# A change to a kernel

A Trainium2 kernel in raw Bass. Each change is traced through the code before it is run; then its result is given, and at the end why.

## The inputs

From the reference program:

~~~python
D_MODEL = 2048
BATCH = 1
SEQ = 256
DEPTH = 2
HEAD_DIM = 128
ATTN_WIDTH = D_MODEL // 2
N_Q_HEADS = ATTN_WIDTH // HEAD_DIM
N_KV_HEADS = max(1, N_Q_HEADS // 4)
GQA_GROUP = N_Q_HEADS // N_KV_HEADS
KV_WIDTH = N_KV_HEADS * HEAD_DIM
WINDOW = 128
BLOCK = 128
GMLP_WIDTH = D_MODEL - ATTN_WIDTH
GMLP_HEAD_DIM = 128
N_GMLP_HEADS = GMLP_WIDTH // GMLP_HEAD_DIM
CHUNK = 128
IN_WIDTH = ATTN_WIDTH + 2 * KV_WIDTH + 2 * GMLP_WIDTH
D_FF = 5632
CONV_WIDTH = 3
ROPE_THETA = 10000.0
EPS = 1e-6
MASK_VALUE = -1e30
DEPTH_2 = 1
ATTN_HEAD_DIM = 64
D_ATTN = D_MODEL // 2
N_ATTN_HEADS = D_ATTN // ATTN_HEAD_DIM
ROT_DIM = ATTN_HEAD_DIM // 4
ROPE_THETA_2 = 500000.0
DILATED_PATTERNS = ((128, 1), (512, 4), (2048, 16))
ATTN_BLOCK = 128
SSM_HEAD_DIM = 64
D_SSM = D_MODEL // 2
N_SSM_HEADS = D_SSM // SSM_HEAD_DIM
SSM_GROUPS = 4
SSM_STATE = 128
CONV_WIDTH_2 = 4
SSD_CHUNK = 128
D_CONV = D_SSM + 2 * SSM_GROUPS * SSM_STATE
DT_MIN = 1e-3
DT_MAX = 1e-1
D_MIX = D_ATTN + D_SSM
def setup_inputs(seed=0):
    out = dict(first_inputs(seed))
    for name, value in second_inputs(seed + 1).items():
        if name != "x":
            out[name + "_2"] = value
    return out
def setup_inputs(seed=0):
    import zlib
    import numpy as np
    out = dict(_drawn_inputs(seed))
    spreads = {}
    factors = {'q_norm_g': 7.435,
     'k_norm_g': 7.569,
     'sink': 8.0,
     'sgu_ln_g': 8.0,
     'sgu_ln_b': 8.0,
     'b_s': 6.525,
     'attn_out_g': 4.281,
     'sgu_out_g': 4.956,
     'norm2_g': 4.859,
     'conv_b': 8.0,
     'g_mix_2': 3.328,
     'g_q_2': 8.0,
     'g_k_2': 8.0,
     'g_attn_out_2': 6.392,
     'conv_b_2': 4.388,
     'd_skip_2': 18.049,
     'g_ssm_out_2': 6.296,
     'g_cross_2': 8.0,
     'g_mem_2': 8.0,
     'g_cq_2': 8.0,
     'g_ck_2': 8.0,
     'g_mlp_2': 12.584}
    for name, (base, spread) in spreads.items():
        noise = np.random.default_rng([zlib.crc32(name.encode()), seed]).standard_normal(out[name].shape)
        drawn = base * np.exp(spread * noise) if base else spread * noise
        out[name] = jnp.asarray(drawn.astype(out[name].dtype))
    for name, factor in factors.items():
        out[name] = (out[name] * factor).astype(out[name].dtype)
    return out
~~~

## The kernel

This version passes the check below. Parts that the changes do not touch are left out, as marked.

~~~python
import math
from contextlib import ExitStack, contextmanager
import numpy as np
import concourse.bass as bass
from concourse import mybir
F32 = mybir.dt.float32
F32R = mybir.dt.float32r
I32 = mybir.dt.int32
ALU = mybir.AluOpType
ACT = mybir.ActivationFunctionType
AX_X = mybir.AxisListType.X
P = 128
T = 256
TB = T // P
D = 2048
KC = D // P
LAYERS = 2
EPS = 1e-6
MASKED = -1e30
PIECE = KC * P
# ... lines 21 to 25 left out
FF1 = 5632
BLOCKS1 = FF1 // 512
# ... lines 28 to 34 left out
UP1, DOWN = 8, 4
UP2 = 4
LAYER_PIECES = IN1 + KC + BLOCKS1 * (UP1 + DOWN)
P_IN, P_OUT, P_FF = 0, IN1, IN1 + KC
P_IN2 = LAYERS * LAYER_PIECES
P_OUT2 = P_IN2 + IN2
P_KV = P_OUT2 + KC
P_CQ = P_KV + CROSS_HEADS
P_CV = P_CQ + CROSS_HEADS
# ... lines 44 to 51 stand in the diff
K_ONES, K_ID, K_ROT, K_LOGC, K_TRI = 0, 128, 256, 384, 896
K_SEL, K_SEL2 = 1280, 1311
NK = 1373
# ... lines 55 to 59 left out
NORMS = 5
SQUARED, SUMMED = 8, 6
PREPS = 3 * KC
W_IN2 = LAYERS * IN1
# ... lines 64 to 66 left out
W_END = W_CV + CROSS_HEADS
LAYER_SUMS = 8 + 4 * BLOCKS1
S_OUT2 = LAYERS * LAYER_SUMS + 1
# ... lines 70 to 77 stand in the diff
        place = {"at": nc.sbuf_base + (-nc.sbuf_base) % 32}
        def at(name, shape, dt, offset):
            return nc.alloc_sbuf_tensor_at(name, [P, *shape], dt, offset=offset)
        def fixed(name, shape, dt=F32):
            t = at(name, shape, dt, place["at"])
            place["at"] += -(-4 * int(np.prod(shape)) // 32) * 32
# ... lines 84 to 88 left out
        AA = place["at"]
# ... lines 90 to 92 left out
        h_hi = fixed("h_hi", [2, 4, T], F32R)
        h_lo = fixed("h_lo", [2, 4, T], F32R)
        AR = place["at"]
# ... lines 96 to 111 left out
        KB = 1024
        proj = arena
        actb_hi = at("actb_hi", [KC, T], F32R, AR)
        actb_lo = at("actb_lo", [KC, T], F32R, AR + 16 * KB)
        cst1 = at("consts1_sb", [NJ], F32, AR + 32 * KB)
        wst = at("w_s_sb", [8, P], F32, AR + 37 * KB)
        prm1 = at("params1_sb", [LAYERS * NP1 + KC], F32, AR + 41 * KB)
# ... lines 119 to 128 stand in the diff
        wdt_hi = at("wdt_hi", [KC * SSM_HEADS + 112], F32R, HA + 5 * KB)
        wdt_lo = at("wdt_lo", [KC * SSM_HEADS + 112], F32R, HA + 6 * KB + 512)
        x_sq = cs2[:].rearrange("p a t -> p (a t)")
# ... lines 132 to 137 stand in the diff
        rot_g = at("rot_gains", [2, P], F32, AR + 44 * KB + 512)
        cos_g = at("cos_gains", [2, T], F32, AR + 45 * KB + 512)
        qf2 = fixed("query_factors", [4, HEADS2 * TB])
        qf = qf2[:, :, 0:HEADS * TB]
        kf = at("key_factors", [4, KV_HEADS * T], F32, HA)
        k_sin = at("keys_sine", [KV_HEADS, T], F32, HA + 8 * KB)
# ... lines 144 to 172 left out
        ps = ctx.enter_context(nc.psum_tensor("ps", [P, 8, 512], F32))
# ... lines 174 to 184 left out
        def psb(a, n):
            return ps[:, a:a + n // 2, :].rearrange("p b (c t) -> p (b c) t", t=T)
# ... lines 187 to 194 left out
        w_ready = sem("w_ready")
        acc_done = sem("acc_done")
# ... lines 197 to 209 left out
        up_copied, up_turned, relu_squared = sem("up_copied"), sem("up_turned"), sem("relu_squared")
# ... lines 211 to 214 left out
        ms_ready = sem("ms_ready")
        root_ready = sem("root_ready")
        rows_ready = sem("rows_ready")
# ... lines 218 to 224 stand in the diff
        h_hi_done = sem("h_hi_done")
        h_split = sem("h_split")
        vT_ready, vt_copied = sem("vT_ready"), sem("vt_copied")
# ... lines 228 to 249 left out
        class Chain:
            def __init__(self, eng, semaphore):
                self.eng, self.sem, self.base, self.n = eng, semaphore, 0, 0
            def __call__(self, ins):
                self.n += 1
                ins.then_inc(self.sem, 1)
                self.eng.wait_ge(self.sem, self.base + self.n)
            @contextmanager
            def loop(self, count, per):
                base, n = self.base, self.n
                with self.eng.Fori(0, count) as i:
                    self.base, self.n = base + n + i * per, 0
                    yield i
                    assert self.n == per, (self.n, per)
                self.base, self.n = base, n + count * per
        block = ctx.enter_context(nc.Block())
        @block.sync
        def _(sp):
            x_parts = xT.rearrange("(c p) t -> p c t", p=P)
            half = PIECE // 2
            sp.dma_start(w_raw[:, 0, 0:half], weights[0, :, 0:half]).then_inc(half_in, 16)
            sp.dma_start(x_fm[:, 0:4], x_parts[:, 0:4]).then_inc(x_in[0], 16)
            sp.dma_start(w_raw[:, 0, half:], weights[0, :, half:]).then_inc(raw_in[0], 16)
            for j in range(1, 4):
                sp.dma_start(x_fm[:, 4 * j:4 * j + 4], x_parts[:, 4 * j:4 * j + 4]).then_inc(x_in[j], 16)
            sp.dma_start(w_raw[:, 1, 0:half], weights[1, :, 0:half]).then_inc(second_half_in, 16)
            sp.dma_start(w_raw[:, 1, half:], weights[1, :, half:]).then_inc(raw_in[1], 16)
            for s in range(2, W_SLOTS):
                sp.dma_start(w_raw[:, s], weights[s]).then_inc(raw_in[s], 16)
            with sp.Fori(1, PIECES // W_SLOTS) as i:
                for s in range(W_SLOTS):
                    piece = weights[sp.snap(W_SLOTS * i + s)]
                    sp.wait_ge(acc_done, W_SLOTS * i + (s + 1 - W_SLOTS))
                    sp.dma_start(w_raw[:, s], piece).then_inc(raw_in[s], 16)
            y = out.rearrange("(b p) d -> p b d", p=P)
            for j in range(DOWN):
                sp.wait_ge(added, S_END - DOWN + j + 1)
                cols = slice(512 * j, 512 * j + 512)
                sp.dma_start(y[:, :, cols], xs[:, :, cols]).then_inc(out_done, 16)
            sp.wait_ge(out_done, 16 * DOWN)
        @block.gpsimd
        def _(pool):
            pool.dma_start(prm1[:, 0:KC], params1[:, 0:KC]).then_inc(gains_in, 16)
            pool.wait_ge(x_in[3], 16)
            pool.dma_start(cst[:], consts).then_inc(ones_in, 16)
            pool.wait_ge(raw_in[3], 16)
            pool.dma_start(prm1[:, KC:], params1[:, KC:]).then_inc(prm_in, 16)
            pool.dma_start(cst1[:], consts1).then_inc(consts_in, 16)
            pool.dma_start(prm2[:, 0:NP2], params2).then_inc(consts_in, 16)
            G = nc.gpsimd
            def add_squares(squared, summed, i, src, norm=None):
                if i == 0:
                    if norm is not None:
                        pool.wait_ge(sums_ready, norm + 1)
                    G.tensor_tensor(sqa[:], src, src, ALU.mult).then_inc(x_squared, 1)
                    pool.wait_ge(x_squared, squared + 1)
                    return
                G.tensor_tensor(sqt[:], src, src, ALU.mult).then_inc(x_squared, 1)
                pool.wait_ge(x_squared, squared + (i + 1))
                G.tensor_tensor(sqa[:], sqa[:], sqt[:], ALU.add).then_inc(x_summed, 1)
# ... lines 310 to 312 left out
            for l in range(LAYERS):
# ... lines 314 to 316 left out
                pool.dma_start(wst[:], w_s[l]).then_inc(sgu_w_in, 16)
                pool.wait_ge(bias_cleared, 1)
                pool.dma_start(bst[0:8, :], b_s[l]).then_inc(sgu_w_in, 16)
# ... lines 320 to 324 left out
                for i in range(3):
# ... lines 326 to 328 left out
                    G.tensor_tensor(sqa[:], sqa[:] if i else proj[:, G1:G1 + 2],
                                    proj[:, G1 + 2 * i + 2:G1 + 2 * i + 4], ALU.add).then_inc(gates_summed, 1)
                pool.wait_ge(mean_ready, l + 1)
                for i in range(4):
                    pool.wait_ge(heads_copied, 2 * l + i // 2 + 1)
                    add_squares(SQ0, SU0, i, proj[:, Q1 + 2 * i:Q1 + 2 * i + 2])
# ... lines 335 to 340 stand in the diff
            pool.wait_ge(added, S_OUT2)
            pool.dma_start(pos_sb[:], positions.to_broadcast([P, T])).then_inc(positions_in, 16)
            pool.wait_ge(gains_ready, 2 * LAYERS + 2)
            pool.wait_ge(sums_ready, N0 + 2)
            for part, (c0, dst) in enumerate(((K2, sq_k2), (Q2, sq_q2))):
                G.tensor_tensor(dst[:], proj[:, c0:c0 + 8], over(cos_g2[:, 1 - part], 8), ALU.mult).then_inc(qk_cos, 1)
            for n in range(4):
                pool.wait_ge(heads_copied, LAYERS * 2 + n + 1)
                add_squares(SQ0, SU0, n, proj[:, Q2 + 2 * n:Q2 + 2 * n + 2], N0 - 1)
            pool.wait_ge(act_ready, KC + LAYERS * PREPS + KC)
# ... lines 351 to 359 left out
        def _(pe):
            mm = nc.tensor.matmul
            A_IN, B_IN = (act_hi, act_lo), (actb_hi, actb_lo)
            def wide(p, w, s, acts, ready=None, chunks=range(KC)):
# ... lines 364 to 378 left out
                if chunks[-1] == KC - 1:
                    last.then_inc(acc_done, 1)
            def opening(p, w, ready, sums=None, turn=None):
                for s in range(3):
                    if sums is not None and s == 0:
                        pe.wait_ge(added, sums - 1)
                    elif sums is not None and s == 2:
                        turn()
                    wide(p + s, w + s, s, A_IN, ready if s == 0 else None, range(8))
                for part in range(8, KC, 4):
                    for s in range(3):
                        wide(p + s, w + s, s, A_IN, ready if s == 0 else None, range(part, part + 4))
# ... lines 391 to 399 stand in the diff
                        hi, lo = w_hi[:, s, c * 512:(c + 1) * 512], w_lo[:, s, c * 512:(c + 1) * 512]
                        mm(o, a_hi, hi, start=first and c == 0, stop=False)
                        mm(o, a_lo, hi, start=False, stop=False)
                        end = mm(o, a_hi, lo, start=False, stop=last and c == 3)
                end.then_inc(acc_done, 1)
            def turned(bank, src, j):
                for c in range(4):
                    for b in range(TB):
                        end = nc.tensor.transpose(ps[:, bank + c // 2, c % 2 * T + b * P:c % 2 * T + (b + 1) * P],
                                                  src[:, b, j * 512 + c * P:j * 512 + (c + 1) * P], ident)
                return end
            def x_quarter(j, sums, ready):
                pe.wait_ge(added, sums)
                pe.wait_ge(act_ready, ready)
                turned(4 + 2 * (j % 2), xs, j).then_inc(x_turned, 1)
# ... lines 415 to 431 left out
            def per_head(n, o, sq, chunks, per_row=1, base=K_SEL):
                pe.wait_ge(squares_ready, n)
                for c in range(chunks):
                    row = c // per_row
# ... lines 436 to 475 left out
            for l in range(LAYERS):
                P0, N0, S0, A0, SU0 = l * LAYER_PIECES, l * NORMS + 1, l * 2, l * PREPS, l * SUMMED + 1
                W0, D0 = l * IN1, l * LAYER_SUMS + 1
# ... lines 479 to 584 left out
                O0, F0 = P0 + P_OUT, P0 + P_FF
                for j in range(4):
                    if j < 2:
                        pe.wait_ge(acc_free, W0 + 4 + IN1 - 2 + 2 * j)
                    else:
                        pe.wait_ge(added, D0 + j - 1)
# ... lines 591 to 594 left out
                for j in range(4):
                    pe.wait_ge(added, D0 + 3 + j)
# ... lines 597 to 599 left out
                    tokens(p, p % W_SLOTS, A_IN, 0, 2 * (j % 2), True, False)
                    if j == 0:
                        pe.wait_ge(act_ready, A0 + KC + 16)
                    elif j == 1:
                        pe.wait_ge(ms_ready, N0 + 5)
                        x_quarter(0, D0 + 5, A0 + 2 * KC)
                    else:
# ... lines 607 to 633 stand in the diff
                        if half == 0:
                            pe.wait_ge(act_ready, A0 + 2 * KC + 4 * q + 4)
# ... lines 636 to 648 stand in the diff
                    pe.wait_ge(added, D2 + j - 1)
                    tokens(P0 + LAYER_PIECES - DOWN + j, j, (h_hi[:, 0], h_lo[:, 0]), 0, 2 * (j % 2))
                    if j:
                        x_quarter(j - 1, D2 + j, A0 + 3 * KC + 4 * max(j - 2, 0))
            N0, S0, A0, B0, SU0 = LAYERS * NORMS + 1, LAYERS * 2, LAYERS * PREPS, LAYERS * 2, LAYERS * SUMMED + 1
# ... lines 654 to 687 left out
            def rotated2(part, c0):
                if part == 0:
                    pe.wait_ge(nat_ready, 1)
                    pe.wait_ge(ms_ready, N0 + 2)
                    pe.wait_ge(gains_ready, 2 * LAYERS + 2)
# ... lines 693 to 731 left out
            def probs_transposed2(n):
                pe.wait_ge(negmax_ready, B0 + n + 1)
                if n == 0:
                    pe.wait_ge(vt_copied, LAYERS + 1)
# ... lines 736 to 903 left out
            pe.wait_ge(vt_copied, LAYERS + 2)
# ... lines 905 to 911 left out
            for j in range(4):
                if j >= 2:
                    pe.wait_ge(added, S_CO + j - 1)
                tokens(P_CO + j, j, A_IN, 0, 2 * (j % 2))
                if j:
# ... lines 917 to 923 stand in the diff
                for q in range(4):
                    tokens(p + q, q, B_IN, 4 * q, 4, q == 0, q == 3)
                    if q == 0 and first:
                        turned_relu(b - 1)
                pe.wait_ge(h_split, H0 + b)
                for j in range(DOWN):
                    pe.wait_ge(added, S_FF2 + 4 * (b - 1) + j - 1)
                    tokens(p + UP2 + j, j, (h_hi[:, 1 - par], h_lo[:, 1 - par]), 0, 2 * (j % 2))
# ... lines 932 to 944 left out
            pe.wait_ge(h_split, H0 + BLOCKS2)
# ... lines 946 to 949 left out
        def _(act):
            A = nc.scalar.activation
            step = Chain(act, act_step)
            def split(p, s):
                act.wait_ge(raw_in[s], 4 * (p - s) + 16)
                A(w_hi[:, s], w_raw[:, s], ACT.Identity).then_inc(hi_done, 1)
            def rounded(dst, src, gain):
                return A(dst, src, ACT.Identity, scale=gain)
            def root_of(k, rows=slice(0, P), dst=root, src=ms):
                act.wait_ge(ms_ready, k + 1)
                A(dst[rows], src[rows], ACT.Sqrt).then_inc(root_ready, 1)
            def prep(dst, src, cols, gains):
                for c in cols:
                    rounded(dst[:, c], src[:, c], gains(c)).then_inc(act_hi_done, 1)
# ... lines 964 to 980 left out
            def copy_probs(n, bank, dst):
                act.wait_ge(probsT_ready, n + 1)
                A(dst[:], psb(bank, 8), ACT.Identity).then_inc(probsT_copied, 1)
            def copy_heads(n, bank, dst, chunks):
                act.wait_ge(heads_ready, n + 1)
                A(dst, psb(bank, chunks), ACT.Identity).then_inc(heads_copied, 1)
# ... lines 987 to 993 left out
            def x_hi(n, j, dst, gains):
                act.wait_ge(x_turned, n + j + 1)
                for c in range(4):
                    src = ps[:, 4 + 2 * (j % 2) + c // 2, c % 2 * T:(c % 2 + 1) * T]
                    rounded(dst[:, 4 * j + c], src, gains(4 * j + c)).then_inc(act_hi_done, 1)
# ... lines 999 to 1003 left out
            A(w_hi[:, 0, 0:half], w_raw[:, 0, 0:half], ACT.Identity).then_inc(half_hi, 1)
            act.wait_ge(gains_in, 16)
            for j in range(4):
                act.wait_ge(x_in[j], 16)
                prep(act_hi, x_fm, range(4 * j, 4 * j + 4), lambda c: prm1[:, C_N1 + c:C_N1 + c + 1])
                if j == 0:
                    act.wait_ge(raw_in[0], 16)
                    A(w_hi[:, 0, half:], w_raw[:, 0, half:], ACT.Identity).then_inc(hi_done, 1)
            act.wait_ge(second_half_in, 16)
            A(w_hi[:, 1, 0:half], w_raw[:, 1, 0:half], ACT.Identity).then_inc(half_hi, 1)
            act.wait_ge(raw_in[1], 16)
            A(w_hi[:, 1, half:], w_raw[:, 1, half:], ACT.Identity).then_inc(hi_done, 1)
            for j in range(4):
                A(sq_x[:, 4 * j:4 * j + 4], x_fm[:, 4 * j:4 * j + 4], ACT.Square).then_inc(first_squares, 1)
            def tick(p, s):
                split(p + AHEAD, (s + AHEAD) % W_SLOTS)
            for l in range(LAYERS):
                P0, N0, A0, M0 = l * LAYER_PIECES, l * NORMS + 1, l * PREPS, l * NP1
                W0, D0, X0 = l * IN1, l * LAYER_SUMS + 1, 8 * l
# ... lines 1023 to 1050 left out
                def attention_hi(cs):
                    act.wait_ge(heads_copied, l * 2 + 2)
                    act.wait_ge(sums_ready, N0 + 3)
                    for c in cs:
                        rounded(mix_hi[:, c], proj[:, Q1 + c], g1(C_AG + c)).then_inc(act_hi_done, 1)
                def copy_gate():
                    act.wait_ge(vnT_ready, l + 1)
                    A(vnt[:].rearrange("p a h t -> p (a h) t"), ps[:, 4:8, :].rearrange("p b (c t) -> p (b c) t", t=P),
                      ACT.Identity).then_inc(vnt_copied, 1)
# ... lines 1060 to 1098 left out
                act.wait_ge(acc_done, P0 + IN1)
                act.wait_ge(gated, l * 2 + 2)
                for c in range(8):
                    rounded(act_hi[:, c], proj[:, U1 + c], g1(C_SG + c)).then_inc(act_hi_done, 1)
                ffn_gain = lambda c: g1(C_N2 + c)
                for m in range(1, KC):
                    tick(O0 + m, m % 4)
                    if m == 5:
                        root_of(N0 + 4, dst=tk[:, 1, 4:6], src=tk[:, 0, 4:6])
                    elif m >= 10 and m % 2 == 0:
                        x_squared(2 * l, m // 2 - 5, D0 + m // 2)
# ... lines 1110 to 1160 stand in the diff
                x_hi(X0, 3, actb_hi, ffn_gain)
                x_root_of(2 * l)
                tick(F0 + 2, 2)
                tick(F0 + 3, 3)
                act.wait_ge(x_factors, 2 * l + 1)
# ... lines 1166 to 1175 stand in the diff
                    step1(2 * i + 2, 0)
                    step1(2 * i + 3, 1)
                step1(BLOCKS1 - 1, 0, last=True)
                D2, P2 = D1 + 4 * (BLOCKS1 - 1), P0 + LAYER_PIECES
# ... lines 1180 to 1191 left out
            def softplus_parts():
# ... lines 1193 to 1195 left out
                A(dtr[0:16, 1], dtr[0:16, 1], ACT.Ln, bias=1.0).then_inc(softplus_out, 1)
# ... lines 1197 to 1203 left out
            def conv_last_tap(c):
# ... lines 1205 to 1207 left out
                A(cv[:, c % 2], proj[:, XBC2 + c], ACT.Identity, scale=e(E_CONV + 5 * c + 3),
                  bias=e(E_CONV + 5 * c + 4)).then_inc(cv_base, 1)
            def conv_silu(c):
                act.wait_ge(cv_done, c + 1)
                A(proj[:, XBC2 + c], cv[:, c % 2], ACT.Silu).then_inc(cv_silu, 1)
            def silu_z(c):
                act.wait_ge(acc_free, W_IN2 + Z2 + c + 5)
                A(proj[:, Z2 + c], proj[:, Z2 + c], ACT.Silu).then_inc(z_silu, 1)
# ... lines 1216 to 1359 left out
            H0 = LAYERS * BLOCKS1
# ... lines 1361 to 1403 left out
        def _(dve):
            V = nc.vector
            tt, stt, ts = V.tensor_tensor, V.scalar_tensor_tensor, V.tensor_scalar
            step = Chain(dve, dve_step)
            hi_of = lambda ap: ap.bitcast(F32)
# ... lines 1409 to 1425 left out
            def x_lo(k0, j, dst, gains):
                for c in range(4):
                    if c % 2 == 0:
                        dve.wait_ge(act_hi_done, k0 + 4 * j + c + 2)
                    src = ps[:, 4 + 2 * (j % 2) + c // 2, c % 2 * T:(c % 2 + 1) * T]
# ... lines 1431 to 1458 left out
            def add_scaled(p, j, r):
                dve.wait_ge(acc_done, p + 1)
                for b in range(TB):
                    dst = xs[:, b, 512 * j:512 * j + 512]
                    last = stt(dst, ps[:, 2 * (j % 2) + b, :], r[:, b:b + 1], dst, ALU.mult, ALU.add)
                last.then_inc(added, 1)
            def add_plain(p, j):
                dve.wait_ge(acc_done, p + 1)
                dst, bank = xs[:, :, 512 * j:512 * j + 512], 2 * (j % 2)
                tt(dst, dst, ps[:, bank:bank + 2, :], ALU.add).then_inc(added, 1)
            def softmax_max(n, bank, s, buf, factors, mask=None, sink=None):
                dve.wait_ge(scores_ready, n + 1)
                src = ps[:, bank:bank + 4, :]
# ... lines 1472 to 1497 left out
            def tick(p, s):
                split(p + AHEAD, (s + AHEAD) % W_SLOTS)
# ... lines 1500 to 1520 left out
            tt(sqa[:], sq_x[:, 0:2], sq_x[:, 2:4], ALU.add).then_inc(x_summed, 1)
            for l in range(LAYERS):
                P0, N0, A0, M0 = l * LAYER_PIECES, l * NORMS + 1, l * PREPS, l * NP1
                W0, D0 = l * IN1, l * LAYER_SUMS + 1
# ... lines 1525 to 1539 left out
                for part, col in enumerate((C_QG, C_KG)):
                    ts(rot_g[:, part], rot1, g1(col), None, ALU.mult)
                    ts(cos_g[:, part], cst1[:, J_COS:J_COS + T], g1(col), None, ALU.mult).then_inc(gains_ready, 1)
# ... lines 1543 to 1546 left out
                def keys():
# ... lines 1548 to 1550 left out
                    tt(k_sin[:], psb(7, 2), over(sin1, 2), ALU.mult).then_inc(keys_out, 1)
# ... lines 1552 to 1558 left out
                    tt(k, k, kf[:, 3].rearrange("p (h t) -> p h t", t=T), ALU.mult).then_inc(qk_roped, 1)
# ... lines 1560 to 1566 left out
                def center():
                    dve.wait_ge(mean_ready, l + 1)
                    stt(gv, over(ps[:, 6, 0:T], 8), -1.0 / 1024, gv, ALU.mult, ALU.add).then_inc(centered, 1)
                def scale_gate():
                    step(inverse_root(N0 + 2, ps[:, 6, 0:T], nrm, 1024))
                    tt(gv, gv, over(nrm, 8), ALU.mult).then_inc(vn_scaled, 1)
# ... lines 1573 to 1575 left out
                def attention_lo(cs):
                    for c in cs:
                        dve.wait_ge(act_hi_done, A0 + KC + c + 1)
                        stt(mix_lo[:, c], proj[:, Q1 + c], g1(C_AG + c), hi_of(mix_hi[:, c]), ALU.mult,
                            ALU.subtract).then_inc(act_ready, 1)
                def gated_values(a, b):
# ... lines 1582 to 1584 left out
                    tt(u, u, psb(4, 8)[:, a:b], ALU.mult).then_inc(gated, 1)
                def copy_first_probs():
                    dve.wait_ge(probsT_ready, 2 * l + 1)
                    V.tensor_copy(pt1[:].rearrange("p a b t -> p (a b) t"), psb(4, 8)).then_inc(probsT_copied, 1)
# ... lines 1589 to 1623 left out
                ffn_gain = lambda c: g1(C_N2 + c)
                for m in range(1, KC):
# ... lines 1626 to 1628 left out
                    tick(O0 + m, m % 4)
                    if m == 5:
                        token_root(N0 + 4, 1)
# ... lines 1632 to 1685 stand in the diff
                x_lo(A0 + 2 * KC, 3, B_IN, ffn_gain)
                x_inverse(2 * l)
# ... lines 1688 to 1697 stand in the diff
                P2 = P0 + LAYER_PIECES
                for j in range(4):
                    add_plain(P2 - 4 + j, j)
# ... lines 1701 to 1714 left out
            tt(wdt_lo[:, 256:], wdt_sb[:, 0:112], hi_of(wdt_hi[:, 256:]), ALU.subtract).then_inc(wdt_ready, 1)
# ... lines 1716 to 1718 left out
            def rotation_tables():
# ... lines 1720 to 1734 left out
                for part, col in enumerate((E_QG, E_KG)):
                    ts(rot_g2[:, part], rot2, e(col), None, ALU.mult)
                    ts(cos_g2[:, part], cs2[:, 0], e(col), None, ALU.mult).then_inc(gains_ready, 1)
            def biased_steps():
# ... lines 1739 to 1741 left out
                stt(dtr[r16, 1], dtf[r16], -1.0, dtf[r16], ALU.mult, ALU.min).then_inc(softplus_in, 1)
# ... lines 1743 to 1759 left out
            def values_copied():
                dve.wait_ge(vT_ready, LAYERS + 1)
                V.tensor_copy(vt2[:].rearrange("p a t -> p (a t)"), ps[:, 4:8, :].rearrange("p b t -> p (b t)")).then_inc(vt_copied, 1)
            def keys_scaled():
                dve.wait_ge(spread_ready, 1)
                k = proj[:, K2:K2 + 8]
                tt(k, k, psb(4, 8), ALU.mult).then_inc(qk_normed, 1)
            def conv_taps(c):
# ... lines 1768 to 1772 left out
                stt(cv[:, c % 2, 3:T], x[:, 0:T - 3], e(E_CONV + 5 * c), cv[:, c % 2, 3:T],
                    ALU.mult, ALU.add).then_inc(cv_done, 1)
# ... lines 1775 to 1781 left out
            def attention_lo2(cs):
                for c in cs:
                    dve.wait_ge(act_hi_done, A0 + KC + c + 1)
                    stt(mix_lo[:, c], proj[:, Q2 + c], e(E_AG + c), hi_of(mix_hi[:, c]), ALU.mult,
                        ALU.subtract).then_inc(act_ready, 1)
            def masked_products():
                dve.wait_ge(cb_ready, 1)
                tt(cbm[:], ps[:, 4:8, 0:3 * P], over(tri, 4), ALU.mult).then_inc(cbm_ready, 1)
# ... lines 1790 to 1795 left out
            def exponents(g):
# ... lines 1797 to 1800 left out
                for i in range(4):
                    h = 4 * g + i
                    src = ps[:, 4 + i // 2, i % 2 * T:(i % 2 + 1) * T]
# ... lines 1804 to 1974 left out
            H0 = LAYERS * BLOCKS1
# ... lines 1976 to 2028 left out
def columns(v):
    return v.reshape(-1, P).T
# ... lines 2031 to 2036 left out
def constants():
# ... lines 2038 to 2066 left out
    consts = np.concatenate([np.ones((P, P), f), eye, rot2, logc, tri, sel, sel2], axis=1)
    consts1 = np.concatenate([rot1, mask1, cos1, sin1], axis=1)
    assert consts.shape[1] == NK and consts1.shape[1] == NJ
    return consts, consts1, freq
def kernel(**inputs):
# ... lines 2072 to 2074 left out
    consts, consts1, freq = constants()
    weights = np.empty((PIECES, P, PIECE), np.float32)
    at = 0
# ... lines 2078 to 2082 left out
    for l in range(LAYERS):
# ... lines 2084 to 2088 left out
        up = token_pieces(a["w_up"][l]).reshape(2, BLOCKS1, 4, P, PIECE).transpose(1, 0, 2, 3, 4)
# ... lines 2090 to 2100 left out
    put(deep_pieces(a["w_co_2"][0]))
    up = token_pieces(a["w_up_2"][0])
    for part in ffn_pieces(up, deep_pieces(a["w_down_2"][0])):
# ... lines 2104 to 2116 stand in the diff
    params2 = np.concatenate([
        columns(a["g_mix_2"][0]), two(a["g_q_2"][0]), two(a["g_k_2"][0]), columns(a["g_attn_out_2"][0]),
        columns(a["g_ssm_out_2"][0]), columns(a["g_cross_2"][0]), columns(a["g_mem_2"][0]),
        two(a["g_cq_2"][0]), two(a["g_ck_2"][0]), columns(a["g_mlp_2"][0]), taps,
        columns(np.repeat(a["d_skip_2"][0], 64)), padded(a["dt_bias_2"][0]), padded(a["a_log_2"][0]), freq], axis=1)
# ... lines 2122 to 2128 stand in the diff
    nc = bacc.Bacc("TRN2", target_bir_lowering=False, num_devices=1)
    args = [nc.dram_tensor(k, v.shape, mybir.dt.from_np(v.dtype), kind="ExternalInput").ap() for k, v in arrays.items()]
    out = nc.dram_tensor("out_x", (T, D), F32, kind="ExternalOutput").ap()
    build(nc, *args, out)
    r = run_bass_kernel_spmd(nc, [arrays], core_ids=[0])
    return np.ascontiguousarray(r.results[0]["out_x"])[None]
~~~

## The check

Each version is built for the chip and then run in the instruction-level simulator with its race detector on. The run must end, and the outputs must be finite and agree with the reference within bounds. A version can fail by a data race, a semaphore race, a deadlock, NaN or inf, wrong values, a read of memory that it has not written, or a refusal by the build. The simulator fills memory that was never written with NaN and refuses most reads of bytes that still belong to an earlier tile.

## Change 1, to the kernel above

~~~diff
--- before.py
+++ after.py
@@ -44,8 +44,8 @@
 P_CO = P_CV + CROSS_HEADS
 P_FF2 = P_CO + 4
 PIECES = P_FF2 + BLOCKS2 * (UP2 + DOWN)
-C_N1, C_QG, C_KG, C_SINK, C_LNG, C_LNB, C_AG, C_SG, C_N2, C_CONV = 0, 16, 17, 18, 26, 34, 42, 50, 58, 74
-NP1 = C_CONV + 2 * FF1 // P * 4
+C_N1, C_QG, C_KG, C_SINK, C_LNG, C_LNB, C_AG, C_SG, C_N2 = 0, 16, 17, 18, 26, 34, 42, 50, 58
+NP1 = 74
 E_MIX, E_QG, E_KG, E_AG, E_SG, E_CROSS, E_MEM, E_CQG, E_CKG, E_MLP = 0, 16, 17, 18, 26, 34, 50, 66, 67, 68
 E_CONV, E_SKIP, E_DTB, E_ALOG, E_FREQ = 84, 164, 172, 173, 174
 NP2 = 175
@@ -70,8 +70,9 @@
 S_CO = S_OUT2 + 8
 S_FF2 = S_CO + 4
 S_END = S_FF2 + 4 * BLOCKS2
-UPS2 = 2 * LAYERS * BLOCKS1
-def build(nc, x, xT, weights, wdt, params1, params2, consts, consts1, w_s, b_s, mem, positions, out):
+UPS2 = LAYERS * BLOCKS1
+UPC2 = 2 * LAYERS * BLOCKS1
+def build(nc, x, xT, weights, wdt, params1, params2, consts, consts1, conv_rows, w_s, b_s, mem, positions, out):
     ctx = ExitStack()
     with ctx:
         sem = lambda name: ctx.enter_context(nc.semaphore(name))
@@ -119,10 +120,9 @@
         assert 4 * (LAYERS * NP1 + KC) <= 3 * KB + 512
         gr = at("gate_tokens", [TB, 512], F32, AA)
         ur = at("up_tokens", [TB, 512], F32, AA + 4 * KB)
-        ga = at("gate_conv", [4, T], F32, AA + 8 * KB)
-        ua = at("up_conv", [4, T], F32, AA + 12 * KB)
-        gs = at("gate_silu", [4, T], F32, AA + 16 * KB)
-        hm = at("hidden", [4, T], F32, AA + 20 * KB)
+        prev = [at(n, [TB, 512], F32, AA + (8 + 4 * i) * KB) for i, n in enumerate(("gate_prev", "up_prev"))]
+        next_ = [at(n, [TB, 512], F32, AA + (16 + 4 * i) * KB) for i, n in enumerate(("gate_next", "up_next"))]
+        hm = at("hidden", [4, T], F32, AA + 8 * KB)
         x_fm = at("x_features", [KC, T], F32, HA)
         sq_x = at("sq_x", [KC, T], F32, AR + 16 * KB)
         wdt_sb = at("wdt_sb", [KC * SSM_HEADS], F32, HA + 4 * KB)
@@ -132,6 +132,7 @@
         r_x, r_a, r_s = tk[:, 3, 0:2], tk[:, 3, 2:4], tk[:, 3, 4:6]
         SK = place["at"]
         sqk1 = fixed("sqk1", [10, T])
+        rows = [at(n, [4, 512], F32, o) for n, o in (("gate_rows", AA + 24 * KB), ("up_rows", SK))]
         pt1 = at("pt1", [TB, 4, T], F32, SK)
         vnt = at("vnt", [TB, 8, P], F32, SK)
         vt1 = at("vt1", [TB, KV_HEADS, P], F32, AR + 28 * KB)
@@ -218,7 +219,9 @@
         spread_ready = sem("spread_ready")
         dve_step = sem("dve_step")
         act_step = sem("act_step")
-        conv_base = sem("conv_base")
+        shift_in = [sem("gate_shift_in"), sem("up_shift_in")]
+        rows_in = [sem("gate_rows_in"), sem("up_rows_in")]
+        edges_zero = sem("edges_zero")
         conv_done = sem("conv_done")
         silu_done = sem("silu_done")
         h_ready = sem("h_ready")
@@ -335,6 +338,31 @@
                 for i in range(4):
                     pool.wait_ge(gated, 2 * l + (1 if i < 3 else 2))
                     add_squares(SQ0 + 4, SU0 + 3, i, proj[:, U1 + 2 * i:U1 + 2 * i + 2], N0 + 3)
+                C0 = 2 * l * BLOCKS1
+                def rows_of(b, half):
+                    n = C0 + 2 * b + half
+                    src = conv_rows[n:n + 1, :].to_broadcast([P, 4 * 512])
+                    pool.dma_start(rows[half][:].rearrange("p a c -> p (a c)"), src).then_inc(rows_in[half], 16)
+                def shifted(b, half):
+                    pool.wait_ge(up_copied, C0 + 2 * b + half + 1)
+                    src, before, after = (gr, ur)[half], prev[half], next_[half]
+                    pool.dma_start(before[1:P], src[0:P - 1]).then_inc(shift_in[half], 16)
+                    pool.dma_start(before[0:1, 1], src[P - 1:P, 0]).then_inc(shift_in[half], 16)
+                    pool.dma_start(after[0:P - 1], src[1:P]).then_inc(shift_in[half], 16)
+                    pool.dma_start(after[P - 1:P, 0], src[0:1, 1]).then_inc(shift_in[half], 16)
+                pool.wait_ge(acc_done, l * LAYER_PIECES + P_FF)
+                for half in range(2):
+                    for edge in (prev[half], next_[half]):
+                        G.memset(edge[:], 0.0).then_inc(edges_zero, 1)
+                pool.wait_ge(edges_zero, 4 * l + 4)
+                for half in range(2):
+                    rows_of(0, half)
+                for b in range(BLOCKS1):
+                    for half in range(2):
+                        shifted(b, half)
+                        if b + 1 < BLOCKS1:
+                            pool.wait_ge(conv_done, C0 + 2 * b + half + 1)
+                            rows_of(b + 1, half)
             N0, SQ0, SU0 = LAYERS * NORMS + 1, LAYERS * SQUARED, LAYERS * SUMMED + 1
             pool.wait_ge(added, S_OUT2 - 4)
             pool.dma_start(wdt_sb[:], wdt.rearrange("p c h -> p (c h)")).then_inc(wdt_in, 16)
@@ -391,9 +419,11 @@
             def factor_row(n):
                 pe.wait_ge(diag_ready, n + 1)
                 mm(ps[:, 7, 0:T], ones, tmp[:], start=True, stop=True).then_inc(row_ready, 1)
-            def tokens(p, s, acts, c0, bank, first=True, last=True):
+            def tokens(p, s, acts, c0, bank, first=True, last=True, between=None):
                 pe.wait_ge(w_ready, p + 1)
                 for b in range(TB):
+                    if b and between is not None:
+                        between()
                     o = ps[:, bank + b, :]
                     for c in range(4):
                         a_hi, a_lo = (a[:, c0 + c, b * P:(b + 1) * P] for a in acts)
@@ -607,27 +637,26 @@
                         x_quarter(j - 1, D0 + 4 + j, A0 + 2 * KC + 4 * (j - 2))
                     tokens(p + 1, (p + 1) % W_SLOTS, A_IN, 4, 2 * (j % 2), False, True)
                 U0, H0, D1 = 2 * l * BLOCKS1, l * BLOCKS1, D0 + 8
-                def turned_up(b, half):
-                    pe.wait_ge(up_copied, U0 + 2 * b + half + 1)
-                    turned(4 + 2 * half, (gr, ur)[half], 0).then_inc(up_turned, 1)
-                def step(b, par, first=False):
+                def hidden_turned(b):
+                    pe.wait_ge(h_ready, H0 + b + 1)
+                    turned(4, ur, 0).then_inc(up_turned, 1)
+                def step(b, par, first=False, last=False):
                     p = F0 + UP1 + (b - 1) * (UP1 + DOWN)
                     for half in range(2):
+                        if first:
+                            pe.wait_ge(up_copied, U0 + half + 1)
                         pe.wait_ge(added, D1 + 4 * (b - 2) + 3 + half)
                         for q in range(4):
                             tokens(p + 4 * half + q, q, B_IN, 4 * q, 2 * half, q == 0, q == 3)
-                            if half == 0 and q == 0 and first:
-                                turned_up(b - 1, 1)
-                            elif half == 1 and q == 0:
-                                pe.wait_ge(conv_done, U0 + 2 * b - 1)
-                                turned_up(b, 0)
+                            if half == 0 and q == (3 if first else 1):
+                                hidden_turned(b - 1)
                     pe.wait_ge(h_split, H0 + b)
                     for j in range(DOWN):
+                        if j < 2:
+                            pe.wait_ge(up_copied, U0 + 2 * b + j + 1)
                         pe.wait_ge(added, D1 + 4 * (b - 1) + j - 1)
-                        tokens(p + UP1 + j, j, (h_hi[:, 1 - par], h_lo[:, 1 - par]), 0, 2 * (j % 2))
-                        if j == 0:
-                            pe.wait_ge(conv_done, U0 + 2 * b)
-                            turned_up(b, 1)
+                        tokens(p + UP1 + j, j, (h_hi[:, 1 - par], h_lo[:, 1 - par]), 0, 2 * (j % 2),
+                               between=(lambda: hidden_turned(b)) if last and j == 3 else None)
                 for half in range(2):
                     pe.wait_ge(added, D1 - 1 + half)
                     for q in range(4):
@@ -636,13 +665,11 @@
                         tokens(F0 + 4 * half + q, q, B_IN, 4 * q, 2 * half, q == 0, q == 3)
                         if q == 0 and half == 0:
                             x_quarter(3, D1, A0 + 2 * KC + 8)
-                        elif q == 0:
-                            turned_up(0, 0)
                 step(1, 1, True)
                 with pe.Fori(0, (BLOCKS1 - 3) // 2) as i:
                     step(2 * i + 2, 0)
                     step(2 * i + 3, 1)
-                step(BLOCKS1 - 1, 0)
+                step(BLOCKS1 - 1, 0, last=True)
                 pe.wait_ge(h_split, H0 + BLOCKS1)
                 D2 = D1 + 4 * (BLOCKS1 - 1)
                 for j in range(DOWN):
@@ -917,7 +944,7 @@
                     x_quarter(j - 1, S_CO + j, A0 + 4 * KC + 4 * max(j - 2, 0))
             H0 = LAYERS * BLOCKS1
             def turned_relu(b):
-                pe.wait_ge(up_copied, UPS2 + b + 1)
+                pe.wait_ge(up_copied, UPC2 + b + 1)
                 turned(6, gr, 0).then_inc(up_turned, 1)
             def step2(b, par, first=False):
                 p = P_FF2 + UP2 + (b - 1) * (UP2 + DOWN)
@@ -1110,51 +1137,36 @@
                     elif m >= 11:
                         x_hi(X0, (m - 11) // 2, actb_hi, ffn_gain)
                 F0, U0, H0, D1 = P0 + P_FF, 2 * l * BLOCKS1, l * BLOCKS1, D0 + 8
-                col = lambda b, c, half, t: prm1[:, bass.ds(M0 + C_CONV + b * 32 + (2 * c + half) * 4 + t, 1)]
                 def copy(b, half, p):
                     act.wait_ge(acc_done, p)
+                    if half == 0:
+                        act.wait_ge(h_ready, H0 + b)
+                    else:
+                        act.wait_ge(up_turned, H0 + b)
                     for t in range(TB):
                         last = A((gr, ur)[half][:, t], ps[:, 2 * half + t, :], ACT.Identity, scale=r_x[:, t:t + 1])
                     last.then_inc(up_copied, 1)
-                def base(b, half):
-                    act.wait_ge(up_turned, U0 + 2 * b + half + 1)
-                    for c in range(4):
-                        last = A((ga, ua)[half][:, c], ps[:, 4 + 2 * half + c // 2, c % 2 * T:(c % 2 + 1) * T], ACT.Identity,
-                                 scale=col(b, c, half, 1), bias=col(b, c, half, 3))
-                        if c % 2:
-                            last.then_inc(conv_base, 1)
                 def silu(b):
                     act.wait_ge(conv_done, U0 + 2 * b + 1)
-                    A(gs[:], ga[:], ACT.Silu).then_inc(silu_done, 1)
+                    A(gr[:], gr[:], ACT.Silu).then_inc(silu_done, 1)
                 def hidden_hi(b, par):
-                    act.wait_ge(h_ready, H0 + b + 1)
-                    A(h_hi[:, par], hm[:], ACT.Identity).then_inc(h_hi_done, 1)
-                def up(p, b, par, first=False):
+                    act.wait_ge(up_turned, H0 + b + 1)
+                    A(h_hi[:, par], psb(4, 4), ACT.Identity).then_inc(h_hi_done, 1)
+                def step1(b, par, first=False, last=False):
+                    p = F0 + UP1 + (b - 1) * (UP1 + DOWN)
                     for k in range(UP1):
                         tick(p + k, k % 4)
-                        if first and k == 1:
-                            base(b - 1, 1)
-                        elif k == (2 if first else 0):
+                        if k == (5 if first else 2):
                             hidden_hi(b - 1, 1 - par)
-                        elif k == 3:
+                        if k == 3:
                             copy(b, 0, p + 4)
-                        elif k == 5:
-                            base(b, 0)
-                        elif k == 6:
+                        elif k == 7:
                             silu(b)
-                        elif k == 7:
                             copy(b, 1, p + 8)
-                def step1(b, par, first=False, last=False):
-                    p = F0 + UP1 + (b - 1) * (UP1 + DOWN)
-                    up(p, b, par, first)
                     for k in range(DOWN):
-                        if last and k == 1:
-                            base(b, 1)
                         tick(p + UP1 + k, k)
-                        if last and k == 1:
-                            hidden_hi(b, par)
-                        elif k == 1:
-                            base(b, 1)
+                    if last:
+                        hidden_hi(b, par)
                 tick(F0, 0)
                 x_squared(2 * l, 3, D1)
                 tick(F0 + 1, 1)
@@ -1166,10 +1178,7 @@
                 copy(0, 0, F0 + 4)
                 for k in range(4, UP1):
                     tick(F0 + k, k % 4)
-                    if k == 5:
-                        base(0, 0)
-                    elif k == 6:
-                        silu(0)
+                silu(0)
                 copy(0, 1, F0 + 8)
                 step1(1, 1, True)
                 with act.Fori(0, (BLOCKS1 - 3) // 2) as i:
@@ -1632,54 +1641,64 @@
                     elif m >= 11 and m % 2:
                         x_lo(A0 + 2 * KC, (m - 11) // 2, B_IN, ffn_gain)
                 F0, U0, H0, D1 = P0 + P_FF, 2 * l * BLOCKS1, l * BLOCKS1, D0 + 8
-                col = lambda b, c, half, t: prm1[:, bass.ds(M0 + C_CONV + b * 32 + (2 * c + half) * 4 + t, 1)]
-                def taps(b, half, t):
-                    dst, bank = (ga, ua)[half], 4 + 2 * half
-                    src = lambda c: ps[:, bank + c // 2, c % 2 * T + t:c % 2 * T + t + T - 1]
-                    for c in range(4):
-                        if t == 0 and c % 2 == 0:
-                            dve.wait_ge(conv_base, 2 * U0 + 4 * b + 2 * half + c // 2 + 1)
-                        out = dst[:, c, 1 - t:T - t]
-                        last = stt(out, src(c), col(b, c, half, 2 * t), out, ALU.mult, ALU.add)
-                    if t == 0:
-                        step(last)
-                    else:
-                        last.then_inc(conv_done, 1)
+                row = lambda half, t: rows[half][:, t:t + 1, :].to_broadcast([P, TB, 512])
+                def tap_products(b, half):
+                    dve.wait_ge(rows_in[half], 16 * (H0 + b + 1))
+                    dve.wait_ge(shift_in[half], 64 * (H0 + b + 1))
+                    dst = (gr, ur)[half]
+                    tt(prev[half][:], prev[half][:], row(half, 0), ALU.mult)
+                    tt(next_[half][:], next_[half][:], row(half, 2), ALU.mult)
+                    step(tt(dst[:], dst[:], row(half, 1), ALU.mult))
+                def tap_sums(b, half, terms):
+                    dst = (gr, ur)[half]
+                    for t in terms:
+                        term = (prev[half][:], next_[half][:], row(half, 3))[t]
+                        last = tt(dst[:], dst[:], term, ALU.add)
+                        if t < 2:
+                            step(last)
+                        else:
+                            last.then_inc(conv_done, 1)
                 def gated_hidden(b):
                     dve.wait_ge(conv_done, U0 + 2 * b + 2)
                     dve.wait_ge(silu_done, H0 + b + 1)
-                    tt(hm[:], gs[:], ua[:], ALU.mult).then_inc(h_ready, 1)
+                    tt(ur[:], gr[:], ur[:], ALU.mult).then_inc(h_ready, 1)
                 def hidden_lo(b, par):
                     dve.wait_ge(h_hi_done, H0 + b + 1)
-                    tt(h_lo[:, par], hm[:], hi_of(h_hi[:, par]), ALU.subtract).then_inc(h_split, 1)
+                    tt(h_lo[:, par], psb(4, 4), hi_of(h_hi[:, par]), ALU.subtract).then_inc(h_split, 1)
                 def step1(b, par, first=False, last=False):
                     p = F0 + UP1 + (b - 1) * (UP1 + DOWN)
                     for k in range(UP1):
                         tick(p + k, k % 4)
                         if first and k == 1:
-                            taps(b - 1, 1, 0)
-                            taps(b - 1, 1, 1)
+                            tap_products(b - 1, 1)
+                        elif first and k == 2:
+                            tap_sums(b - 1, 1, range(3))
+                        if k == (2 if first else 0):
                             gated_hidden(b - 1)
-                        elif k == (2 if first else 1):
+                        elif k == (5 if first else 2):
                             hidden_lo(b - 1, 1 - par)
-                        elif k == 5:
-                            taps(b, 0, 0)
-                            taps(b, 0, 1)
+                        if k == 5:
+                            tap_products(b, 0)
+                        elif k == 6:
+                            tap_sums(b, 0, range(3))
                     for k in range(DOWN):
+                        if last and k == 0:
+                            tick(p + UP1, 0)
+                            tap_products(b, 1)
+                        add_plain(p + UP1 + k, k)
+                        if not last or k:
+                            tick(p + UP1 + k, k)
                         if last and k == 1:
-                            taps(b, 1, 0)
-                            taps(b, 1, 1)
+                            tap_sums(b, 1, range(3))
                             gated_hidden(b)
-                        add_plain(p + UP1 + k, k)
-                        tick(p + UP1 + k, k)
-                        if last and k == 1:
-                            hidden_lo(b, par)
                         elif not last and k == 1:
-                            taps(b, 1, 0)
+                            tap_products(b, 1)
                         elif not last and k == 2:
-                            taps(b, 1, 1)
+                            tap_sums(b, 1, [0])
                         elif not last and k == 3:
-                            gated_hidden(b)
+                            tap_sums(b, 1, [1, 2])
+                    if last:
+                        hidden_lo(b, par)
                 tick(F0, 0)
                 tick(F0 + 1, 1)
                 x_mean(2 * l)
@@ -1688,10 +1707,11 @@
                 for k in range(2, UP1):
                     tick(F0 + k, k % 4)
                     if k == 5:
-                        taps(0, 0, 0)
-                        taps(0, 0, 1)
+                        tap_products(0, 0)
+                    elif k == 6:
+                        tap_sums(0, 0, range(3))
                 step1(1, 1, True)
-                with step.loop((BLOCKS1 - 3) // 2, 4) as i:
+                with step.loop((BLOCKS1 - 3) // 2, 12) as i:
                     step1(2 * i + 2, 0)
                     step1(2 * i + 3, 1)
                 step1(BLOCKS1 - 1, 0, last=True)
@@ -2104,13 +2124,13 @@
         put(part)
     assert at == PIECES
     wdt = a["w_in_2"][0][:, IN2 * P:].reshape(KC, P, SSM_HEADS).transpose(1, 0, 2)
-    layers = []
+    layers, conv_rows = [], []
     for l in range(LAYERS):
         taps = np.concatenate([a["conv_w"][l], a["conv_b"][l][None]])
-        taps = taps.reshape(4, 2, BLOCKS1, 4, P).transpose(4, 2, 3, 1, 0).reshape(P, -1)
+        conv_rows.append(taps.reshape(4, 2, BLOCKS1, 512).transpose(2, 1, 0, 3).reshape(2 * BLOCKS1, 4 * 512))
         layers += [columns(a["norm1_g"][l]), columns(a["q_norm_g"][l]), columns(a["k_norm_g"][l]),
                    repeated(a["sink"][l]), columns(a["sgu_ln_g"][l]), columns(a["sgu_ln_b"][l]),
-                   columns(a["attn_out_g"][l]), columns(a["sgu_out_g"][l]), columns(a["norm2_g"][l]), taps]
+                   columns(a["attn_out_g"][l]), columns(a["sgu_out_g"][l]), columns(a["norm2_g"][l])]
     params1 = np.concatenate(layers + [columns(a["g_mix_2"][0])], axis=1)
     two = lambda v: np.tile(columns(v)[:, 0:1] if v.size == P else v.reshape(-1, 1), (P // v.size, 1))
     taps = np.concatenate([a["conv_w_2"][0], a["conv_b_2"][0][None]]).reshape(5, 16, P).transpose(2, 1, 0).reshape(P, -1)
@@ -2122,7 +2142,7 @@
     assert params1.shape[1] == LAYERS * NP1 + KC and params2.shape[1] == NP2
     arrays = {
         "x": a["x"][0], "xT": a["x"][0].T, "weights": weights, "wdt": wdt, "params1": params1, "params2": params2,
-        "consts": consts, "consts1": consts1, "w_s": a["w_s"].transpose(0, 3, 1, 2),
+        "consts": consts, "consts1": consts1, "conv_rows": np.concatenate(conv_rows), "w_s": a["w_s"].transpose(0, 3, 1, 2),
         "b_s": a["b_s"], "mem": a["mem_2"][0].T, "positions": a["positions_2"],
     }
     arrays = {f"in_{k}": np.ascontiguousarray(v) for k, v in arrays.items()}
~~~

### Trace

1. The hunks, in order.
 - Constants: C_CONV is dropped and NP1 becomes 74.
 - UPS2 is halved to LAYERS * BLOCKS1 = 22; UPC2 = 44; `build` takes conv_rows.
 - Buffers: ga, ua, gs go. prev sits at AA+8/12 KB, next_ at AA+16/20 KB, hm moves to AA+8 KB.
 - rows: gate_rows at AA+24 KB, up_rows at SK, 8 KB each.
 - Semaphores: conv_base goes; shift_in, rows_in (two each) and edges_zero come.
 - Pool: row broadcasts, four shift DMAs per half, memsets.
 - PE: `tokens` gets `between`; `hidden_turned` replaces `turned_up` (banks 4, 5); waits on up_copied move.
 - `turned_relu` uses UPC2.
 - ACT: `base` goes, silu runs in place in gr, `hidden_hi` reads PSUM.
 - DVE: taps become products and sums on token-major tiles; loop count 12.
 - Host: conv_rows array.

2. Host data. Do rows carry the right taps? `taps.reshape(4, 2, BLOCKS1, 512).transpose(2, 1, 0, 3)` gives [block, half, tap, 512], 22 rows per layer. The read index is `n = C0 + 2 * b + half` with C0 = 22·l, so layer 1 block 10 half 1 is row 43 of 44. The old code used column 0 on the previous token, 1 on the centre, 2 on the next, 3 as bias. The new one multiplies prev by row 0, dst by row 1, next_ by row 2 and adds row 3. These agree. NP1 = 58 + 16 = 74; the prm1 assert needs 4·(148+16) = 656 bytes.

3. Shift semantics. Token b·128+p is at partition p, slot b. `before[1:P] <- src[0:P-1]` covers both slots, and `before[0:1, 1] <- src[P-1:P, 0]` joins the halves; `after` mirrors it. prev[0, slot 0] and next_[127, slot 1] come only from the memset. Do those zeros survive the in-place product? 0 times a finite tap is 0, and no DMA touches those two rows, so all 11 blocks see zero. The memsets are waited by `pool.wait_ge(edges_zero, 4 * l + 4)` before any DMA.

4. Space and first overwrite. act_hi and act_lo (16 KB each, F32R [KC,T]) most plausibly fill AA..AA+32 KB; the allocating lines are left out. gate_rows ends at AA+32 KB exactly. up_rows ends 8 KB into sqk1's 10 KB. hm shares gate_prev but has no printed use in the first FFN. The pool begins with `pool.wait_ge(acc_done, l * LAYER_PIECES + P_FF)`, after the last output-projection matmul, so PE readers of act_hi/act_lo, pt1 and vnt have finished. The x_squared scratch x_sq views cs2, created before SK exists; its address is left out.

5. DMA semaphores. Four DMAs of 16 per half give 64; DVE waits `64 * (H0 + b + 1)`: 64 at b=0, 704 at b=10, 1408 at the end of layer 1. Can later increments meet an early wait? shifted(b+1, half) waits for that block's up_copied. copy(b+1,0) waits h_ready H0+b+1 and copy(b+1,1) waits up_turned H0+b+1, both after DVE consumed block b. The Trainium skill warns that only the full count means landed, and this wait takes the full total with no later DMA in flight. rows_in: rows_of(b+1) follows conv_done C0+2b+half+1, whose increment sits on the last reader, the row 3 sum. Closed.

6. Overwrite hazards in gr, ur, prev.
 - copy(b,0) overwrites gr: gated_hidden(b-1) was its last reader, covered by h_ready H0+b.
 - copy(b,1) overwrites ur: the transpose of b-1 was last, covered by up_turned H0+b.
 - The centre product overwrites gr/ur while shift DMAs read them? DVE has waited for all four.
 - shifted(b) overwrites prev/next_: the pool has already waited conv_done for block b-1 on that half.

7. DVE chain. Only the third product carries `step`; are prev and next_ safe to read afterwards? The Trainium skill's Vector page says a semaphore removes the stale same-engine read-after-write; the queue is FIFO. The wait on the third product follows the first two. Each sum then has its own step, and the final conv_done increment is waited by gated_hidden. Steps per block: 1+2 per half, 6 per block, 12 per trip, matching `step.loop(..., 12)`.

8. PSUM banks 4, 5. hidden_turned(b) writes `ps[:, 4 + c // 2]`; psb(4, 4) reads the same two banks. Does it overrun hidden_lo(b-1)? It waits h_ready for b, and gated_hidden(b) follows hidden_lo(b-1) on DVE; hidden_lo waits h_hi_done, so ACT and DVE do not read together. At the end, x_quarter(0) into bank 4 follows `h_split, H0 + BLOCKS1`. x_quarter(3) uses 6 and 7. `tt(h_lo, psb(4, 4), ...)` has one PSUM input, which is legal.

9. PSUM banks 0–3. Block b's up results are read by copy(b, half). For b=1, PE waits up_copied U0+half+1 before overwriting block 0's. For every step, down j=0,1 wait up_copied U0+2b+j+1, and j=2,3 wait added. The next up half waits D1+4(b-2)+3+half: at b=2, D1+3 and D1+4, the adds of down(0) j=2 and j=3 on banks 0 and 2. Closed.

10. Deadlock, first trip. PE step 1 finishes pieces p..p+3, then hidden_turned(0) wants h_ready H0+1. DVE reaches gated_hidden(0) at k=2 after sums(0,1). That needs shift(0,1), which needs copy(0,1), issued by ACT before step1 with up_turned threshold H0. ACT copy(1,0) at k=3 wants acc_done p+4 and h_ready H0+1, both met. hidden_hi(0) at k=5 follows the transpose.
 Does `tick` hold anything? It splits piece p+k+AHEAD, whose load needs acc_done three below that index; AHEAD is left out, but with at most 3 it asks only for pieces before p+k.

11. Deadlock, middle trip. PE q=1 transpose of b-1 needs DVE k=0, which needs sums(b-1,1) from the previous down. ACT k=2 gets up_turned; k=3 copies gate; the pool shifts; DVE k=5, 6 finish conv_done U0+2b+1; ACT k=7 does silu then copy(b,1). PE down j=1 waits that copy. DVE products(b,1) follow add_plain(1), which needs only j=1. The pool's wait for conv_done(b,1) comes after shifted(b,1) is issued. No cycle.

12. Last trip. PE j=3 calls hidden_turned(10) between its token halves; the j=3 group is open in bank 2 while banks 4, 5 are written. h_ready comes at DVE k=1 after sums, before add_plain(2) and add_plain(3), so j=3 is not needed for it. DVE's early tick(p+8) needs ACT's down k=0 tick, after copy(10,1). The lambda binds step's b, not the loop's. hidden_hi and hidden_lo then close, and DVE adds the final down pieces.

13. Second FFN counts. up_turned now rises once per block, 22 in all, matching UPS2; up_copied rises twice, 44 = UPC2, and `turned_relu` is updated. The other uses of UPS2 are left out; up_turned waits would fit. The next layer's act_hi writes follow the final h_split chain, after every reader of gr, prev and rows.

14. Forecast. No fault stands. The riskiest new access is the shift DMA into prev/next_ beside DVE readers, closed by the pool's conv_done wait plus `dve.wait_ge(shift_in[half], 64 * (H0 + b + 1))`. Remaining doubt lies in left-out lines: the act allocation, AHEAD, the UPS2 users. The version is expected to pass.

Verdict before the run: it passes the check (chance of passing: 82 in 100).

### Result

The version passed the check. It also gave the right result on a Trainium2 chip.

## Why change 1 passed

A near version failed with a data race:

~~~text
PsumBankConflict: PSUM bank conflict (core 0): PE WRITE(ps) and the earlier Activation READ(ps) both use PSUM bank 2, partitions 0-31, and nothing orders them: the earlier instruction is Activation instruction #205 and engine PE is only synchronized with Activation instructions through #203.
Prior Instruction I-13645 : ACT Activation wait:S[up_turned]>=1 out=[dt.float32@up_tokens_77_set:[[1024, 128], [1, 512]]] in=[dt.float32@ps_set+1024:[[4096, 128], [1, 512]], 0, dt.float32@token_factors_69_set+24:[[32, 128], [1, 1]], 0] func=ActivationFunctionType.Identity 
[cut]
~~~

From that version to this one:

~~~diff
--- before.py
+++ after.py
@@ -637,5 +637,5 @@
                         x_quarter(j - 1, D0 + 4 + j, A0 + 2 * KC + 4 * (j - 2))
                     tokens(p + 1, (p + 1) % W_SLOTS, A_IN, 4, 2 * (j % 2), False, True)
-                H0, D1 = l * BLOCKS1, D0 + 8
+                U0, H0, D1 = 2 * l * BLOCKS1, l * BLOCKS1, D0 + 8
                 def hidden_turned(b):
                     pe.wait_ge(h_ready, H0 + b + 1)
@@ -644,4 +644,6 @@
                     p = F0 + UP1 + (b - 1) * (UP1 + DOWN)
                     for half in range(2):
+                        if first:
+                            pe.wait_ge(up_copied, U0 + half + 1)
                         pe.wait_ge(added, D1 + 4 * (b - 2) + 3 + half)
                         for q in range(4):
@@ -651,4 +653,6 @@
                     pe.wait_ge(h_split, H0 + b)
                     for j in range(DOWN):
+                        if j < 2:
+                            pe.wait_ge(up_copied, U0 + 2 * b + j + 1)
                         pe.wait_ge(added, D1 + 4 * (b - 1) + j - 1)
                         tokens(p + UP1 + j, j, (h_hi[:, 1 - par], h_lo[:, 1 - par]), 0, 2 * (j % 2),
~~~

The easiest place to break was the reuse of up-projection banks 0 to 3 by the down matmuls. ACT drains banks 2 and 3 in `copy(b, 1, p + 8)`, and down j=1 writes the same banks.

The earlier kernel ordered these through `turned_up`: its `up_copied` wait for half 0 came during the up matmuls, and for half 1 after down j=0. The change deletes `turned_up`. The protection is now `if j < 2: pe.wait_ge(up_copied, U0 + 2 * b + j + 1)`.

The near version lacks it. Its message names an ACT read of `ps_set+1024` (1024 / 512 = bank 2) into `up_tokens`, waiting `S[up_turned]>=1`. With `act.wait_ge(up_turned, H0 + b)` that fits copy(1,1), t=0, in layer 0. The PE write is not printed; likely it is down j=1 of step 1, where the new wait asks for U0 + 4, the count copy(1,1) itself gives.

The other added wait, `if first:`, guards block 0's copies in banks 0 to 3; the message does not show that pair racing.

The deciding rule comes from the message and from the Trainium skill's PSUM page: a TensorE write and a ScalarE read of one bank and quadrant must be ordered, and the chip does not arbitrate. The near version on a chip: not run.

The trace in hindsight. Step 9 decided it: it quoted the down waits on `up_copied` and the wait for b=1, the lines the near version lacked. Step 14 ranked the shift DMAs as riskiest instead.

Step 12 is false in "the j=3 group is open in bank 2": `between` runs at `if b and between is not None`, when the b=0 group has already ended with `stop` in bank 2 and the b=1 group in bank 3 has not begun. The conclusion stands.

Step 7 is loose in "Each sum then has its own step": only the first two sums of a half call `step`, and the third carries the `conv_done` increment. Its count of 1+2 per half is right.

Steps 4, 10 and 13 leaned on left-out lines: the place of act_hi and act_lo, AHEAD, and other uses of UPS2. The pass shows that none of these broke the run; it does not print their values.

To carry over. When a change removes a PE transpose step, list the semaphore waits it carried, and check that each later matmul writing a PSUM bank still waits for the ACT copy that drains that bank.
